# AdaLN layer with convolution, gated recurrence and product-key expert retrieval

A Trainium2 kernel in Tile, and a series of changes to it. Each change is traced through the code, then its result is given.

The kernel runs 1024 tokens in two 512-token chunks through normalisation, a depthwise convolution, a gated recurrence with a carried state, output projections and a product-key expert layer. TensorE multiplies fp32 operands that `split` cuts into F32R high and low parts, while ScalarE and VectorE do the splitting, activations and elementwise work, and DMAs stage intermediates in DRAM tiles. Blocks 3, 6 and 7 fetch their experts by indirect DMA on GpSimd into `gt` tiles, and the other blocks use two passes over all experts in `dense`. `Side` generators interleave background jobs such as `pick`, `gather` and `finish` with the main instruction stream at set rates per `tick()`. Tile derives the semaphores from tile accesses, and each pool's slots bound how far loads run ahead.

## The inputs

The reference program's inputs, by name, type and shape:

~~~text
x: float32 [1, 1024, 1024]
c: float32 [1, 1024]
ada_w: float32 [1, 1024, 6144]
ada_b: float32 [1, 6144]
norm1_g: float32 [1, 1024]
w_in: float32 [1, 1024, 8192]
lb_logits: float32 [2, 1024]
hg_norm_g: float32 [1, 1024]
w_a: float32 [1, 1024, 1024]
conv_w: float32 [1, 31, 1024]
conv_b: float32 [1, 1024]
conv_ln_g: float32 [1, 1024]
conv_ln_b: float32 [1, 1024]
w_b: float32 [1, 1024, 1024]
w_out: float32 [1, 1024, 1024]
norm2_g: float32 [1, 1024]
peer_wq: float32 [1, 1024, 2048]
peer_keys: float32 [1, 8, 2, 128, 128]
peer_u: float32 [1, 16384, 1024]
peer_v: float32 [1, 16384, 1024]
final_g: float32 [1024]
~~~

## The kernel

This version passes the check below. Parts that the changes do not touch are left out, as marked.

~~~python
from collections import deque
from contextlib import ExitStack
from itertools import chain
import numpy as np
import concourse.bass as bass
from concourse import mybir
F32 = mybir.dt.float32
F32R = mybir.dt.float32r
BF16 = mybir.dt.bfloat16
I32 = mybir.dt.int32
U32 = mybir.dt.uint32
AF = mybir.ActivationFunctionType
OP = mybir.AluOpType
AX = mybir.AxisListType
PSUM = bass.MemoryType.PSUM
P = 128
S = 1024
D = 1024
KB = D // P
EPS = 1e-6
TAPS = 31
HALO = TAPS - 1
HEADS = 8
TOPK = 16
NKEYS = 128
T = 512
NB = T // P
CHUNKS = S // T
PASSES = [[0, 1, 2], [4, 5]]
WIDE = 3
GATHERED = [3, 6, 7]
TICKS = [11, 2]
LAST_STEPS = 40
IGRP = 8
TG = 16
LAG = 2
AHEAD = 2
RATE_PICK = 0.82
RATE_GATHER = 0.35
RATE_PICK_END = 1.1
RATE_GATHER_END = 0.25
HASTE = 1.1
HASTE_PICK = 2.0
LATER = 300
SOONER = 300
WEIGHTS = 300
NORM_LATER = 100
TAIL_LATER = 200
REC_BUFS = 2
NORM_RATE = 0.5
NORM_AT = 0
END_WAIT = 12
ACC = 2
REC_RATE = 1.6
GL_BUFS = 4
BEATS = 3
GAT_BUFS = 2
GAT_MORE = 2
VRAW = 2
TAP_RATE = 0.9
ADA_RATE = 0.2
ROWS = [TOPK // (a + 1) for a in range(TOPK)]
NCAND = sum(ROWS)
LEVELS = [64, 32, 16, 8, 4, 2]
NEG = -3.0e38
LBMIN = 2.0 ** -63
SEL = 4
CONST_LATER = 200
ASK_FIRST = 2
ADA_MOD = 1
KEEP = ("w_in", "w_a", "w_out", "wq")
def bcast_row(ap, n):
    return bass.AP(tensor=ap.tensor, offset=ap.offset, ap=[[0, P], [1, n]])
class Side:
    def __init__(self, tc, later):
        self.jobs = []
        self.tc = tc
        self.later = later
    def start(self, gen, rate):
        self.jobs.append([gen, rate, 0.0, 0])
        return self.jobs[-1]
    def step(self, job):
        self.tc.cur_priority += self.later
        idle = next(job[0], self)
        more = idle is not self
        self.tc.cur_priority -= self.later
        job[3] += idle is None
        if not more and job in self.jobs:
            self.jobs.remove(job)
        return more
    def tick(self):
        for job in list(self.jobs):
            job[2] += job[1]
            while job[2] >= 1:
                job[2] -= 1
                if not self.step(job):
                    break
    def drain(self):
        while self.jobs:
            self.step(self.jobs[0])
    def until(self, ready):
        while not ready():
            for job in list(self.jobs):
                self.step(job)
def layer_kernel(tc, a, out):
    def tile_pool(name, bufs, right=False, **kw):
        if right:
            kw["side"] = "right"
        return tc.tile_pool(name=name, bufs=bufs, reuse_waits="tile", **kw)
# ... lines 110 to 112 left out
    def work_taps(n):
        while n and taps:
            f, *args = taps.popleft()
            f(*args)
            n -= 1
    beats, seen = deque(maxlen=BEATS), [0]
    def tick():
        code = nc.cur_bb.bb.instructions
        n = len(code)
        for i in range(n - 1, seen[0] - 1, -1):
            if code[i].engine == mybir.EngineType.DVE:
                beats.append(code[i].name)
                break
        side.tick()
        if len(beats) == BEATS:
            for ins in code[n:]:
                if ins.engine == mybir.EngineType.DVE:
                    tc.add_manual_dep(ins, beats[0], mybir.DependencyInfo(
                        mybir.DependencyClass.NoSync, mybir.DependencyReason.DATA), reason="pace")
        rec.tick()
        norm.tick()
        tail.tick()
        due[0] = min(due[0] + TAP_RATE, 2.0)
        work_taps(int(due[0]))
        due[0] -= int(due[0])
        seen[0] = len(code)
    ctx = ExitStack()
    with ctx:
        def pool(name, bufs, space=None, right=False):
            kw = {"space": space} if space else {}
            if right:
                kw["side"] = "right"
            return ctx.enter_context(tile_pool(name=name, bufs=bufs, **kw))
# ... lines 146 to 149 left out
        spare = [ctx_gps.enter_context(tile_pool(name="gps", bufs=1, space=PSUM, side="right"))]
        turn = [0, 0]
        def bank():
            turn[0] += 1
            return spare[turn[0] % len(spare)].tile([P, 4, P], F32, name="gps")
        def cload(name, shape, dt=F32, where=const):
            t = where.tile(shape, dt, name=name)
            nc.sync.dma_start(t, a[name])
            return t
# ... lines 159 to 166 left out
        lmask = const.tile([P, len(LEVELS) + 1, 64], mybir.dt.int8, name="lmask8")
        with tile_pool(name="mask", bufs=1) as mp:
            nc.vector.tensor_copy(lmask, cload("lmask", [P, len(LEVELS) + 1, 64], I32, mp))
        tc.cur_priority -= CONST_LATER
        meanw = const.tile([P, P], F32, name="meanw")
        nc.vector.memset(meanw, 1.0 / D)
        def rstd_of(ssq, n, scale, tag):
            m = small.tile([P, n], F32, name=tag + "m")
            nc.vector.tensor_scalar(m, ssq, -0.5 * scale, -0.5 * EPS, op0=OP.mult, op1=OP.add)
            t = small.tile([P, n], F32, name=tag + "t")
            r = small.tile([P, n], F32, name=tag + "r")
            ti, ri = t.bitcast(I32), r.bitcast(I32)
            nc.vector.tensor_single_scalar(ti, m.bitcast(I32), 1, op=OP.arith_shift_right)
            nc.vector.tensor_scalar(ri, ti, -1.0, float(0x5F3759DF - (1 << 30) - (1 << 22)), op0=OP.mult, op1=OP.add)
            for _ in range(3):
                nc.vector.tensor_mul(t, m, r)
                nc.vector.tensor_mul(t, t, r)
                nc.vector.scalar_tensor_tensor(r, t, 1.5, r, op0=OP.add, op1=OP.mult)
            return r
        lb = const.tile([P, KB], F32, name="lb")
        lbc = const.tile([P, KB], F32, name="lbc")
        lmx = small.tile([P, KB], F32, name="lmx")
        le = small.tile([P, 2, KB], F32, name="le")
# ... lines 190 to 198 left out
        rows = dram.tile([8, D], F32, name="rows")
        SH1, A1, G1, SH2, A2, G2 = range(6)
        def ada(js, cols=None):
            with tile_pool(name="ada", bufs=2, side="right") as ap_:
                cT = cload("cT", [P, KB], where=ap_)
                cs = ap_.tile([P, KB], F32, name="cs", bufs=1)
                nc.scalar.activation(cs, cT, AF.Sigmoid)
                nc.vector.tensor_mul(cs, cs, cT)
                csd = ap_.tile([P, KB], F32, name="csd", bufs=1)
                nc.vector.tensor_single_scalar(csd, cs, float(D), op=OP.mult)
                csb = ap_.tile([P, KB, P], F32, name="csb", bufs=1)
                nc.vector.tensor_copy(csb, cs[:, :, None].to_broadcast([P, KB, P]))
                for j in js:
# ... lines 212 to 214 left out
                    if not cols:
                        b = ap_.tile([P, 512], F32, name="adab")
                        nc.sync.dma_start(b, bcast_row(a["ada_b"][512 * j:512 * j + 512], 512))
                        if scaled:
                            g = ap_.tile([P, 512], F32, name="adag")
                            nc.sync.dma_start(g, bcast_row(a["norm2_g"][hs], 512))
                    ps = bank().rearrange("p x i -> p (x i)")
                    for kh in range(2):
                        w = ap_.tile([P, 4, 512], F32, name="adaw", bufs=4 if cols else 2)
                        nc.sync.dma_start(w, a["ada_w"][j][:, 4 * kh:4 * kh + 4])
                        for k in range(4):
# ... lines 226 to 228 left out
                            elif x == 0:
                                acc = ap_.tile([P, 512], F32, name="adaa")
# ... lines 231 to 236 left out
                    r = ap_.tile([P, 512], F32, name="adar")
# ... lines 238 to 252 left out
        def row(where, i, name, bufs=1):
            t = where.tile([P, D], F32, name=name, bufs=bufs)
            nc.sync.dma_start(t, bcast_row(rows[i], D))
            return t
        def split(hi, lo, src):
            nc.scalar.activation(hi, src, AF.Copy)
            nc.vector.tensor_sub(lo, src, hi.bitcast(F32))
        def transpose_split(pp, src, hi, lo, b):
            for k0 in range(0, KB, 4):
                ps = pp.tile([P, 4, P], F32, name="hps")
                for k in range(4):
                    nc.tensor.transpose(ps[:, k], src[:, P * (k0 + k):P * (k0 + k + 1)], ident)
                d = (slice(None), slice(k0, k0 + 4), slice(P * b, P * b + P))
                split(hi[d], lo[d], ps)
        h1d = dram.tile([S, D], F32, name="h1d")
        u2d = dram.tile([S, D], F32, name="u2d")
        mbd = dram.tile([P, KB, S], F32, name="mbd")
        sgd = dram.tile([P, KB, S], F32, name="sgd")
        cvd = dram.tile([P, KB, S], F32, name="cvd")
        ogd = dram.tile([P, KB, S], F32, name="ogd")
        u2s = dram.tile([len(PASSES), 2, P, KB, P * WIDE], F32, name="u2s")
        wd = dram.tile([S // TG, P, NKEYS, TG], F32, name="wd")
        ad = dram.tile([NKEYS, P, P * len(PASSES[1])], F32, name="ad")
        GQ, GF, GI, GG, GCA, GCB, GGA, GGB = range(8)
        class Mm:
            def __init__(self, mc, plan):
                self.wp = mc.enter_context(tile_pool(name="wp", bufs=4))
                self.acc = mc.enter_context(tile_pool(name="acc", bufs=ACC, space=PSUM))
                self.hps = mc.enter_context(tile_pool(name="hps", bufs=6 - ACC, space=PSUM))
                spare.append(mc.enter_context(tile_pool(name="gpx", bufs=1, space=PSUM)))
                mc.callback(spare.pop)
                self.plan = deque(plan)
                self.state = mc.enter_context(tile_pool(name="st", bufs=1)).tile([P, HEADS, P], F32, name="state")
# ... lines 286 to 290 left out
            def prepare(self):
                if self.plan:
# ... lines 293 to 295 left out
                    for k in range(2):
                        raw = self.wp.tile([P, 4, 256], F32, name="raw", bufs=2)
                        nc.sync.dma_start(raw, a[name][i][:, 4 * k:4 * k + 4])
                        hi = self.wp.tile([P, 4, 256], F32R, name="whi")
                        lo = self.wp.tile([P, 4, 256], F32R, name="wlo")
                        kept = self.kept.get((name, i, k))
                        if kept is None:
                            split(hi, lo, raw)
                            if (name, i) in self.plan and name in KEEP:
                                self.kept[name, i, k] = dram.tile([P, 4, 256], F32, name=f"{name}{i}lo{k}")
# ... lines 306 to 312 left out
            def weights(self, name, i):
                if not self.ready:
                    self.prepare()
                n, j, r = self.ready.popleft()
                assert (n, j) == (name, i)
                self.ahead = not self.ready
                return r
# ... lines 320 to 329 left out
            def feat(self, w, m, act):
                s = slice(P * m, P * m + P)
                ps = self.acc.tile([P, T], F32, name="acc")
                self.mm3(ps, lambda i, k: w[k // 4][i][:, k % 4, s],
                         lambda i, k: act[i][k] if isinstance(act[i], list) else act[i][:, k], 2)
                return ps
            def halves(self, w, act):
                r = [self.acc.tile([P, T], F32, name="acc") for _ in range(2)]
                for t in (slice(0, T // 2), slice(T // 2, T)):
                    for m in range(2):
                        s = slice(P * m, P * m + P)
                        self.mm3(r[m][:, t], lambda i, k: w[k // 4][i][:, k % 4, s], lambda i, k: act[i][:, k, t], 4)
                return r
            def tok(self, ws, bs, act):
                ps = self.acc.tile([P, 2, 256], F32, name="acc")
                for x, (w, b) in enumerate(zip(ws, bs)):
                    s = slice(P * b, P * b + P)
                    self.mm3(ps[:, x], lambda i, k: act[i][:, k, s], lambda i, k: w[k // 4][i][:, k % 4], 4)
                return ps
        def normed(M, where, raw):
            for b in range(S // P):
                xt = where.tile([P, D], F32, name="xt", bufs=2)
                nc.sync.dma_start(xt, a["x"][P * b:P * b + P])
                xn = where.tile([P, D], F32, name="xn", bufs=2)
                ssq = small.tile([P, 1], F32, name="ssq")
# ... lines 355 to 357 left out
                for k0 in range(0, KB, 4):
                    ps = M.hps.tile([P, 4, P], F32, name="hps")
                    for k in range(4):
                        nc.tensor.transpose(ps[:, k], xn[:, P * (k0 + k):P * (k0 + k + 1)], ident)
                    nc.scalar.activation(raw[:, k0:k0 + 4, P * b:P * b + P], ps, AF.Copy)
        def modulate(raw, u, cols):
            for c in range(CHUNKS):
                for k in range(KB):
                    t = raw[:, k, T * c:T * c + T]
                    nc.vector.tensor_scalar(t, t, cols[A1][:, k:k + 1], cols[SH1][:, k:k + 1],
                                            op0=OP.mult, op1=OP.add)
                    split(u[c][0][:, k], u[c][1][:, k], t)
        def gate(M, where, u, sec, g, dst):
            wg = M.weights("w_in", 4 * sec + g)
            sg = where.tile([P, 2, S], F32, name="sgo")
            for m in range(2):
                for c in range(CHUNKS):
                    nc.scalar.activation(sg[:, m, T * c:T * c + T], M.feat(wg, m, u[c]), AF.Sigmoid)
            nc.sync.dma_start(dst[:, 2 * g:2 * g + 2], sg)
        def conv_in(M, cp, u, g):
            wb = M.weights("w_in", 4 * GCB + g)
            sg = cp.tile([P, 2, S], F32, name="sg")
# ... lines 380 to 383 left out
            for m in range(2):
                while len(taps) > TAPS * (GL_BUFS - 1):
                    work_taps(1)
                gl = cp.tile([P, HALO + S], F32, name="gl", bufs=GL_BUFS)
# ... lines 388 to 394 left out
        def tap(cp, gl, ys, cb, j):
            if j == 0:
                ys.append(cp.tile([P, S], F32, name="y", bufs=2))
# ... lines 398 to 404 left out
        def conv_norm(M, cp, c):
            cv = []
            for k in range(KB):
                cv.append(cp.tile([P, T], F32, name=f"cv{k}"))
                nc.sync.dma_start(cv[k], cvd[:, k, T * c:T * c + T])
            yield
            ps = M.hps.tile([P, T], F32, name="hps")
            for k in range(KB):
                nc.tensor.matmul(ps, meanw, cv[k], start=k == 0, stop=k == KB - 1)
            mean = cp.tile([P, T], F32, name="mean")
            nc.scalar.activation(mean, ps, AF.Copy)
            yield
            ps = M.hps.tile([P, T], F32, name="hps")
            for k in range(KB):
                nc.vector.tensor_sub(cv[k], cv[k], mean)
                sq = cp.tile([P, T], F32, name="sq", bufs=2)
# ... lines 421 to 423 left out
            vv = cp.tile([P, T], F32, name="sq", bufs=2)
# ... lines 425 to 430 left out
            nc.vector.tensor_mul(vv, vv, rs)
            nc.vector.tensor_scalar(vv, vv, -0.5, 1.5, op0=OP.mult, op1=OP.add)
            nc.vector.tensor_mul(rs, rs, vv)
            for k in range(KB):
                y = cv[k]
                nc.vector.scalar_tensor_tensor(y, y, vecs[:, 1, k:k + 1], rs, op0=OP.mult, op1=OP.mult)
                sq = cp.tile([P, T], F32, name="sq", bufs=2)
                nc.scalar.activation(sq, y, AF.Sigmoid, bias=vecs[:, 2, k:k + 1])
                nc.vector.scalar_tensor_tensor(y, y, vecs[:, 2, k:k + 1], sq, op0=OP.add, op1=OP.mult)
                nc.sync.dma_start(cvd[:, k, T * c:T * c + T], y)
                yield
        def parts(where, src, c, name):
            hi, lo = [], []
            raw = [where.tile([P, T], F32, name=name + "lo", bufs=KB + 1) for _ in range(KB)]
            for k in range(KB):
                nc.sync.dma_start(raw[k], src[:, k, T * c:T * c + T])
            for k in range(KB):
                hi.append(where.tile([P, T], F32R, name=f"{name}hi{k}", bufs=1))
                lo.append(where.tile([P, T], F32R, name=name + "lo", bufs=KB + 1))
                split(hi[k], lo[k], raw[k])
            return hi, lo
        def conv_out(M, c):
            with tile_pool(name="co", bufs=2) as cp:
                ch = parts(cp, cvd, c, "ch")
                for g in range(4):
                    wy = M.weights("w_b", g)
                    for m in range(2):
                        d = mbd[:, 2 * g + m, T * c:T * c + T]
                        sg = cp.tile([P, T], F32, name="sgb", bufs=1)
                        nc.sync.dma_start(sg, d)
                        nc.vector.tensor_mul(sg, M.feat(wy, m, ch), sg)
                        nc.sync.dma_start(d, sg)
        def merge(M, where, c, mg):
            ts = slice(T * c, T * c + T)
            with tile_pool(name="mgt", bufs=2, right=not c) as mt:
                og = parts(mt, ogd, c, "og")
                for g in range(4):
                    wy = M.weights("w_a", g)
                    for m in range(2):
                        k = 2 * g + m
                        sg = mt.tile([P, T], F32, name="sg2")
                        nc.sync.dma_start(sg, sgd[:, k, ts])
                        mb = mt.tile([P, T], F32, name="mb")
# ... lines 474 to 477 left out
        def out_norm(M, c, mg, u2):
            with tile_pool(name="on", bufs=2) as mt:
                grow, arow, shrow = (row(mt, v, f"row{v}") for v in (G1, A2, SH2))
                h = mt.tile([P, NB, D], F32, name="h", bufs=1)
                ssq = [small.tile([P, 2], F32, name=f"ssq{b}") for b in range(NB)]
                last = None
                def turn(b, un):
                    transpose_split(M.hps, un, u2[0], u2[1], b)
                    gb = NB * c + b
                    for n, blocks in enumerate(PASSES):
                        if gb in blocks:
                            o = P * blocks.index(gb)
                            for x in range(2):
                                nc.sync.dma_start(u2s[n, x, :, :, o:o + P],
                                                  u2[x][:, :, P * b:P * b + P].bitcast(F32))
                for p in range(2):
                    ws = [M.weights("w_out", 2 * p), M.weights("w_out", 2 * p + 1)]
                    cs = slice(512 * p, 512 * p + 512)
                    for b in range(NB):
                        r = slice(T * c + P * b, T * c + P * b + P)
                        xt = mt.tile([P, 512], F32, name="xr")
# ... lines 499 to 507 left out
                        if p == 1:
                            nc.vector.tensor_add(ssq[b][:, 0:1], ssq[b][:, 0:1], ssq[b][:, 1:2])
                            un = mt.tile([P, D], F32, name="un")
# ... lines 511 to 516 left out
        def project(M, hp, g, u):
            q = hp.tile([P, 2, T], F32, name="q", bufs=2)
# ... lines 519 to 522 left out
            f = hp.tile([P, 2, T], F32, name="f", bufs=2)
# ... lines 524 to 529 left out
            v = hp.tile([P, NB, 256], F32, name="v", bufs=2)
# ... lines 531 to 534 left out
            zg = hp.tile([P, NB, 256], F32, name="zg", bufs=2)
# ... lines 536 to 541 left out
        def recurs(M, hp, c, u, between):
            scanm = hp.tile([P, P], F32, name="scanm")
# ... lines 544 to 553 left out
        def recur(M, hp, g, c, z, scanm):
            q, f = z
            shape = [P, 2, T]
            bc = hp.tile(shape, F32, name="bc")
            e = hp.tile(shape, F32, name="e", bufs=REC_BUFS)
            k = hp.tile(shape, F32, name="k")
# ... lines 560 to 566 left out
            sc = hp.tile([P, 2, NB, P], F32, name="sc")
            def ch(t, m, b):
                return t[:, m, P * b:P * b + P]
            for m in range(2):
                ps = M.hps.tile([P, NB, P], F32, name="hps")
# ... lines 572 to 575 left out
            def place(li, h, ps):
                dst = sc.rearrange("p m b (g x) -> p (m b) g x", x=2 * h)[:, :, :, h:]
                src = ps.rearrange("p m b (g x) -> p (m b) g x", x=h)
                mask = lmask[:, li].rearrange("p (g x) -> p g x", x=h)[:, None].to_broadcast([P, 2 * NB, 64 // h, h])
                nc.vector.copy_predicated(dst, mask, src)
            qk = hp.tile(shape, F32, name="qk", bufs=REC_BUFS)
            pair = qk[:, :, :T // 2]
            def half(t, x):
                return t.rearrange("p m (g x) -> p m g x", x=2)[:, :, :, x]
# ... lines 585 to 587 left out
            ps = M.hps.tile([P, 2, NB, 64], F32, name="hps")
# ... lines 589 to 592 left out
            for li, h in reversed(list(enumerate(LEVELS))):
                e = hp.tile(shape, F32, name="e", bufs=REC_BUFS)
                qk = hp.tile(shape, F32, name="qk", bufs=REC_BUFS)
# ... lines 596 to 603 left out
                ps = M.hps.tile([P, 2, NB, 64], F32, name="hps")
# ... lines 605 to 612 left out
            e = hp.tile(shape, F32, name="e", bufs=REC_BUFS)
            qk = hp.tile(shape, F32, name="qk", bufs=REC_BUFS)
# ... lines 615 to 618 left out
            el = small.tile([P, 2, NB], F32, name="el")
# ... lines 620 to 626 left out
            for m in range(2):
                ps = M.hps.tile([P, NB, P], F32, name="hps")
# ... lines 629 to 635 left out
            o = hp.tile([P, NB, 256], F32, name="o")
            news = [M.hps.tile([P, NB, P], F32, name="hps") for _ in range(2)]
            st = hp.tile(shape, F32, name="e", bufs=REC_BUFS).rearrange("p m (b t) -> p m b t", t=P)
            def vb(m, b):
                return v[:, b, P * m:P * m + P]
            def follow(m, b):
                was = M.state[:, 2 * g + m] if b == 0 else st[:, m, b - 1]
                to = M.state[:, 2 * g + m] if b == NB - 1 else st[:, m, b]
                nc.vector.scalar_tensor_tensor(to, was, el[:, m, b:b + 1], news[m][:, b], op0=OP.mult, op1=OP.add)
# ... lines 645 to 650 left out
            for m in range(2):
                ps = M.hps.tile([P, NB, P], F32, name="hps")
# ... lines 653 to 660 left out
            hrow = hp.tile([P, 256], F32, name="hrow")
# ... lines 662 to 664 left out
            ssq = small.tile([P, 2 * NB], F32, name="hssq")
# ... lines 666 to 672 left out
        def recur_end(M, hp, g, o, c):
            for _ in range(END_WAIT):
                yield
            for m in range(2):
                ps = M.hps.tile([P, NB, P], F32, name="hps")
# ... lines 678 to 680 left out
                og = hp.tile([P, T], F32, name="og")
                nc.scalar.activation(og, ps.rearrange("p b t -> p (b t)"), AF.Copy)
                nc.sync.dma_start(ogd[:, 2 * g + m, T * c:T * c + T], og)
        def topk(vals, idx, src, work):
            nc.vector.max(vals[:, 0:8], src)
            nc.vector.max_index(idx[:, 0:8], vals[:, 0:8], src)
            nc.vector.match_replace(work, vals[:, 0:8], src, NEG)
            nc.vector.max(vals[:, 8:16], work)
            nc.vector.max_index(idx[:, 8:16], vals[:, 8:16], work)
        def ask(M, c, u2):
            with tile_pool(name="ask", bufs=2, side="right") as rt:
                keys = rt.tile([P, 2 * HEADS, NKEYS], F32, name="keys", bufs=1)
                nc.sync.dma_start(keys, a["keysT"])
                sv = [peer.tile([P, 2 * HEADS, TOPK], F32, name=f"sv{b}") for b in range(NB)]
                si = [peer.tile([P, 2 * HEADS, TOPK], mybir.dt.uint16, name=f"si{b}") for b in range(NB)]
                for h in range(HEADS):
                    w = M.weights("wq", h)
                    first = M.halves(w, u2) if h < ASK_FIRST else None
                    for m in range(2):
                        l = 2 * h + m
                        qt = rt.tile([P, T], F32, name="qt")
                        nc.scalar.activation(qt, first[m] if first else M.feat(w, m, u2), AF.Copy)
                        ps = M.hps.tile([P, NB, P], F32, name="hps")
                        for b in range(NB):
                            nc.tensor.matmul(ps[:, b], qt[:, P * b:P * b + P], keys[:, l], start=True, stop=True)
                        st = rt.tile([P, NB, P], F32, name="st")
                        nc.scalar.activation(st, ps, AF.Copy)
                        for b in range(NB):
                            wk = rt.tile([P, P], F32, name="wk")
                            topk(sv[b][:, l], si[b][:, l], st[:, b], wk)
                return {NB * c + b: (sv[b], si[b]) for b in range(NB)}
        def own(b):
            return b if b in GATHERED else b % NB
        def select(sp, b, sv, si):
            n = HEADS * TOPK
            tab = sp.tile([P, 2, TOPK, SEL * TOPK], BF16, name="tab")
            for x in range(2):
                nc.scalar.activation(tab[:, x], tri[:, x, :, None].to_broadcast([P, TOPK, SEL * TOPK]), AF.Copy)
            fi = sp.tile([P, 2 * HEADS, TOPK], BF16, name="fi")
            nc.vector.tensor_copy(fi, si)
            s4 = sv.rearrange("p (h x) k -> p h x k", x=2)
            cand = sp.tile([P, HEADS, NCAND], F32, name="cand")
# ... lines 723 to 732 left out
            ts = sp.tile([P, HEADS, TOPK], F32, name="ts")
            pos = sp.tile([P, HEADS, TOPK], U32, name="pos")
            for h in range(HEADS):
                wk = sp.tile([P, NCAND], F32, name="wk2", bufs=2)
                topk(ts[:, h], pos[:, h], cand[:, h], wk)
                yield
            tx = sp.tile([P, HEADS, TOPK], F32, name="tx")
            nc.vector.tensor_sub(tx, ts, ts[:, :, 0:1].to_broadcast([P, HEADS, TOPK]))
            nc.scalar.activation(ts, tx, AF.Exp)
            pf = sp.tile([P, n], BF16, name="pf")
            nc.vector.tensor_copy(pf, pos.rearrange("p h k -> p (h k)"))
            yield
            ij = peer.tile([P, 2, n], F32, name=f"ij{own(b)}")
            m = SEL * TOPK
            f4 = fi.rearrange("p (h x) k -> p x k h", x=2)
            def rows(v):
                return v[:, None, :].to_broadcast([P, TOPK, m])
            def lookup(dst, one, x, hs):
                ix = sp.tile([P, TOPK, SEL, TOPK], BF16, name="ix")
                nc.scalar.activation(ix, f4[:, x, :, hs, None].to_broadcast([P, TOPK, SEL, TOPK]), AF.Copy)
                ix = ix.rearrange("p a h k -> p a (h k)")
                nc.vector.tensor_mul(ix, one, ix)
                total(dst, ix)
            def total(dst, v):
                for w in (8, 4, 2):
                    nc.vector.tensor_add(v[:, :w], v[:, :w], v[:, w:2 * w])
                nc.vector.tensor_add(dst, v[:, 0], v[:, 1])
            for x in range(HEADS // SEL):
                hs = slice(SEL * x, SEL * x + SEL)
                cs = slice(m * x, m * x + m)
                ge = sp.tile([P, TOPK + 1, m], BF16, name="ge")
                nc.vector.memset(ge[:, TOPK], 0.0)
                nc.vector.tensor_tensor(ge[:, :TOPK], rows(pf[:, cs]), tab[:, 0], op=OP.is_ge)
                one = sp.tile([P, TOPK, m], BF16, name="one")
# ... lines 767 to 769 left out
                col = sp.tile([P, m], BF16, name="col")
# ... lines 771 to 778 left out
            sm = small.tile([P, HEADS], F32, name="sm")
            nc.vector.tensor_reduce(sm, ts, axis=AX.X, op=OP.add)
            nc.vector.reciprocal(sm, sm)
            gate = peer.tile([P, HEADS, TOPK], F32, name=f"gate{own(b)}")
            nc.vector.tensor_mul(gate, ts, sm[:, :, None].to_broadcast([P, HEADS, TOPK]))
            yield
            return ij, gate.rearrange("p h k -> p (h k)")
        def numbers(ij):
            n = HEADS * TOPK
            ei = gats[0].tile([P, n], I32, name="ei", bufs=2)
            ef = gats[0].tile([P, n], F32, name="act", bufs=1)
            nc.vector.scalar_tensor_tensor(ef, ij[:, 0], float(NKEYS), ij[:, 1], op0=OP.mult, op1=OP.add)
            nc.vector.tensor_copy(ei, ef)
            return ei
        def line():
            turn[1] += 1
            return gats[turn[1] % len(gats)].tile([P, D], F32, name="gt")
        def gathered(table, ei, j):
            gt = line()
            nc.gpsimd.indirect_dma_start(out=gt, out_offset=None, in_=a[table],
                                         in_offset=bass.IndirectOffsetOnAxis(ap=ei[:, j:j + 1], axis=0))
            return gt
        def gather_u(b):
            n = HEADS * TOPK
            while b not in picked or not gats:
                yield True
            ij, gate = picked[b]
            ei = number[b] = numbers(ij)
            ut = gats[0].tile([P, D], F32, name="ut", bufs=1)
            nc.sync.dma_start(ut, u2d[P * b:P * b + P])
            act = gats[0].tile([P, n], F32, name="act", bufs=1)
# ... lines 810 to 816 left out
        def gather_v(b):
            y = gats[0].tile([P, D], F32, name="yg", bufs=1)
            ei, w = number[b], picked[b][1]
            for j in range(HEADS * TOPK):
                gt = gathered("peer_v", ei, j)
                if j == 0:
                    nc.vector.tensor_scalar(y, gt, w[:, 0:1], None, op0=OP.mult)
                else:
                    nc.vector.scalar_tensor_tensor(y, gt, w[:, j:j + 1], y, op0=OP.mult, op1=OP.add)
                yield
            while not fin:
                yield True
            nc.vector.tensor_mul(y, y, fin["grow"])
            yield from finish(b, y)
        def spread(sp, b, ij, w):
            ps = bank()
            for x, src in enumerate((ij[:, 0], ij[:, 1], w)):
                nc.tensor.transpose(ps[:, x], src, ident)
            tr = sp.tile([P, 3, P], F32, name="tr")
            nc.vector.tensor_copy(tr, ps[:, :3])
            yield
            hot = out_ = wt = None
            for n in range(P // 4 + 2):
                if out_:
                    ps, c = out_
                    if c % TG == 0:
                        wt = sp.tile([P, NKEYS, TG], F32, name="wt")
                    nc.scalar.activation(wt[:, :, c % TG:c % TG + 4], ps.rearrange("p x i -> p i x"), AF.Copy)
                    if c % TG == TG - 4:
                        nc.sync.dma_start(wd[(P * b + c) // TG], wt)
                    out_ = None
                if hot:
                    oj, oi, c = hot
                    ps = bank()
                    for x in range(4):
                        nc.tensor.matmul(ps[:, x], oj[:, x], oi[:, x], start=True, stop=True)
                    out_, hot = (ps, c), None
                if n < P // 4:
                    oj = sp.tile([P, 4, P], F32, name="oj", bufs=2)
                    oi = sp.tile([P, 4, P], F32, name="oi", bufs=2)
                    for x in range(4):
                        t = 4 * n + x
                        nc.scalar.activation(oj[:, x], iota, AF.Abs, bias=tr[:, 1, t:t + 1], scale=-1.0)
                        nc.vector.tensor_scalar(oi[:, x], iota, tr[:, 0, t:t + 1], tr[:, 2, t:t + 1],
                                                op0=OP.is_equal, op1=OP.mult)
                    nc.scalar.activation(oj, oj, AF.Relu, bias=1.0, scale=-1.0)
                    hot = oj, oi, 4 * n
                if n <= P // 4:
                    yield
            done.add(b)
        done, picked, number, fin, gats = set(), {}, {}, {}, []
        def pick(res):
            sc = ExitStack()
            for c in range(CHUNKS):
                blocks = range(NB * c, NB * c + NB)
                while not res.keys() >= set(blocks):
                    yield True
                sc.close()
                if not c:
                    gats.append(ctx.enter_context(tile_pool(name="gat0", bufs=GAT_BUFS, side="right")))
                for b in sorted(blocks, key=lambda b: (b != GATHERED[c], b)):
                    with tile_pool(name="sel", bufs=1, side="right") as sl:
                        picked[b] = yield from select(sl, b, *res[b])
                if c:
                    gats.append(ctx.enter_context(tile_pool(name="gat1", bufs=GAT_MORE, side="right")))
                sp = sc.enter_context(tile_pool(name="spr", bufs=1, side="right"))
                for b in blocks:
                    if b not in GATHERED:
                        yield from spread(sp, b, *picked[b])
            sc.close()
        def gather():
            for b in GATHERED:
                yield from gather_u(b)
                yield from gather_v(b)
        def dense(fc, gathers):
            n = P * WIDE
            sizes = [P * len(blocks) for blocks in PASSES]
            lag = AHEAD + LAG
            end = len(PASSES) * NKEYS
            yps = fc.enter_context(tile_pool(name="yps", bufs=1, space=PSUM))
            ups = fc.enter_context(tile_pool(name="ups", bufs=1, space=PSUM))
            dp = fc.enter_context(tile_pool(name="dp", bufs=2))
            upc = fc.enter_context(ExitStack())
            up = upc.enter_context(tile_pool(name="up", bufs=2))
            fin["pool"] = dp
            fin["grow"] = row(dp, G2, "g2row")
            fin["fg"] = dp.tile([P, D], F32, name="fg", bufs=1)
            nc.sync.dma_start(fin["fg"], bcast_row(a["final_g"], D))
            raw_u, raw_v, cut_u, cut_v, acts, wg, ag, ws, u2, ys = ({} for _ in range(10))
            late = []
            def cut(pool, raw, name, shape, bufs=2):
                hi = pool.tile(shape, F32R, name=name + "hi", bufs=bufs)
                lo = pool.tile(shape, F32R, name=name + "lo", bufs=bufs)
                split(hi, lo, raw)
                return hi, lo
            def cut_half(s, kh):
                if s < NKEYS:
                    cut_u[s, kh] = cut(up, raw_u[s][:, 4 * kh:4 * kh + 4], "u", [P, 4, P], 4)
            def tokens():
                for kh in range(2):
                    u2[kh] = up.tile([P, 2, 4, sum(sizes)], F32R, name=f"u2{kh}", bufs=1)
                    o = 0
                    for p, m in enumerate(sizes):
                        for x in range(2):
                            nc.sync.dma_start(u2[kh][:, x, :, o:o + m].bitcast(F32),
                                              u2s[p, x, :, 4 * kh:4 * kh + 4, :m])
                        o += m
            def dots(s, p):
                m, off = sizes[p], p * sizes[0]
                ps = ups.tile([P, n], F32, name="ups")
# ... lines 927 to 939 left out
                if p == 0:
                    acts[s] = dp.tile([P, n], F32, name="act", bufs=AHEAD + 2)
                    nc.scalar.activation(acts[s], ps, AF.Gelu)
                else:
                    t = dp.tile([P, m], F32, name="actb")
                    nc.scalar.activation(t, ps[:, :m], AF.Gelu)
                    nc.sync.dma_start(ad[s], t)
            def kept_acts(s):
                i = s % NKEYS
                ag[s // IGRP] = late[0].tile([P, IGRP, sizes[1]], F32, name="agrp")
                nc.sync.dma_start(ag[s // IGRP], ad[i:i + IGRP].rearrange("i p t -> p i t"))
            def weigh(s):
# ... lines 952 to 956 left out
                hi = dp.tile([P, n], F32R, name="whi", bufs=LAG + 1)
                lo = dp.tile([P, n], F32R, name="wlo", bufs=LAG + 1)
                split(hi[:, :m].rearrange("p (b t) -> p b t", t=TG), lo[:, :m].rearrange("p (b t) -> p b t", t=TG), w)
                ws[s] = hi, lo
            def add(s, xs):
                p, i = divmod(s, NKEYS)
                whi, wlo = ws[s]
                vhi, vlo = cut_v[s]
                first, last = i == 0, i == NKEYS - 1
                for x in xs:
                    b = PASSES[p][x]
                    r = slice(P * x, P * x + P)
                    if first:
                        ys[x] = [yps.tile([P, 512], F32, name=f"y{x}{dh}") for dh in range(2)]
                    for dh in range(2):
                        c = slice(512 * dh, 512 * dh + 512)
                        nc.tensor.matmul(ys[x][dh], whi[:, r], vhi[:, c], start=first, stop=False)
                        nc.tensor.matmul(ys[x][dh], whi[:, r], vlo[:, c], start=False, stop=False)
                    for dh in range(2):
                        c = slice(512 * dh, 512 * dh + 512)
                        nc.tensor.matmul(ys[x][dh], wlo[:, r], vhi[:, c], start=False, stop=last)
                    if last:
                        y = fin["pool"].tile([P, D], F32, name="yf", bufs=2)
                        for dh in range(2):
                            c = slice(512 * dh, 512 * dh + 512)
                            nc.vector.tensor_mul(y[:, c], ys[x][dh], fin["grow"][:, c])
                        side.start(finish(b, y), 0.5)
                    else:
                        tick()
                if xs[-1] == len(PASSES[p]) - 1:
                    del ws[s], cut_v[s]
            def close():
                tc.cur_priority -= SOONER
                halves = [slice(512 * dh, 512 * dh + 512) for dh in range(2)]
                steps = [(ws.pop(s), cut_v.pop(s)) for s in range(end - 2, end)]
                for x, b in enumerate(PASSES[-1]):
                    r = slice(P * x, P * x + P)
                    y, h = fin[b]
                    ssq = small.tile([P, 2], F32, name="fssq2")
                    for dh, c in enumerate(halves):
                        for n, ((whi, wlo), (vhi, vlo)) in enumerate(steps):
                            nc.tensor.matmul(ys[x][dh], whi[:, r], vhi[:, c], start=False, stop=False)
                            nc.tensor.matmul(ys[x][dh], whi[:, r], vlo[:, c], start=False, stop=False)
                            nc.tensor.matmul(ys[x][dh], wlo[:, r], vhi[:, c], start=False, stop=n == 1)
                        tick()
                        nc.vector.tensor_mul(y[:, c], ys[x][dh], fin["grow"][:, c])
                        nc.vector.tensor_add(y[:, c], y[:, c], h[:, c])
                        nc.scalar.activation(h[:, c], y[:, c], AF.Square, accum_out=ssq[:, dh:dh + 1])
                    nc.vector.tensor_add(ssq[:, 0:1], ssq[:, 0:1], ssq[:, 1:2])
                    q = rstd_of(ssq[:, 0:1], 1, 1.0 / D, "rs")
                    for c in halves:
                        nc.vector.scalar_tensor_tensor(y[:, c], y[:, c], q, fin["fg"][:, c], op0=OP.mult, op1=OP.mult)
                        nc.sync.dma_start(out[P * b:P * b + P, c], y[:, c])
                tc.cur_priority += SOONER
            tokens()
            for s in range(-IGRP, end + lag):
                if s in (-IGRP, NKEYS):
                    left = 2 * HEADS * TOPK * len(GATHERED) - gathers[3]
                    gathers[1] = (left - LAST_STEPS) / (TICKS[0] * (NKEYS - 4)) * HASTE if s < 0 else (
                        left / (TICKS[1] * (NKEYS - 8)) * HASTE)
                j = s - AHEAD + IGRP - 2
                if 0 <= j < end and j % IGRP == 0:
                    p, i = divmod(j, NKEYS)
                    if i == 0:
                        side.until(lambda: done.issuperset(PASSES[p]))
                    t0, m = P * PASSES[p][0] // TG, sizes[p]
                    wg[j // IGRP] = dp.tile([P, n // TG, IGRP, TG], F32, name="wgrp")
# ... lines 1024 to 1027 left out
                if s == NKEYS:
                    upc.close()
                    late.append(upc.enter_context(tile_pool(name="bp", bufs=2)))
                    kept_acts(s)
                j = s + 4
                if 0 <= j < NKEYS:
                    raw_u[j] = up.tile([P, KB, P], F32, name="uraw", bufs=2)
                    nc.sync.dma_start(raw_u[j], a["peer_uT"][j])
                j = s - lag + 3
                if 0 <= j < end:
                    i = j % NKEYS
                    raw_v[j] = dp.tile([P, D], F32, name="vraw", bufs=VRAW)
                    nc.sync.dma_start(raw_v[j], a["peer_v"][P * i:P * i + P])
# ... lines 1041 to 1043 left out
                j = s - lag + 1
                if 0 <= j < end:
                    cut_v[j] = cut(dp, raw_v.pop(j), "v", [P, D])
                j = s - lag
                blocks = range(len(PASSES[j // NKEYS])) if 0 <= j < end - 2 else []
                if 0 <= s < NKEYS:
                    dots(s, 0)
                if 0 <= s - AHEAD < end:
                    weigh(s - AHEAD)
                if blocks and 0 <= s < NKEYS:
                    add(j, blocks[:2])
                    blocks = blocks[2:]
                if 0 <= s < NKEYS:
                    dots(s, 1)
                if blocks:
                    add(j, blocks)
                if j == end - 16:
                    ep = fc.enter_context(tile_pool(name="end", bufs=1, side="right"))
                    for b in PASSES[-1]:
                        fin[b] = [ep.tile([P, D], F32, name=f"{n_}{b}") for n_ in ("ye", "he")]
                        nc.sync.dma_start(fin[b][1], h1d[P * b:P * b + P])
            close()
        def finish(b, y):
            ht = line()
            nc.sync.dma_start(ht, h1d[P * b:P * b + P])
            yield
            nc.vector.tensor_add(y, y, ht)
            yield
            ssq = small.tile([P, 1], F32, name="fssq")
            nc.scalar.activation(ht, y, AF.Square, accum_out=ssq)
            yield
            r = rstd_of(ssq, 1, 1.0 / D, "rs")
            nc.vector.scalar_tensor_tensor(y, y, r, fin["fg"], op0=OP.mult, op1=OP.mult)
            nc.sync.dma_start(out[P * b:P * b + P], y)
# ... lines 1078 to 1080 left out
        def whole(name, n=4):
            return [(name, g) for g in range(n)]
        heads = plan[16:]
        later = whole("w_a") + whole("w_out") + whole("wq", 8)
        plan += whole("w_b") + later + heads + whole("w_b") + later
        with ExitStack() as mc:
            M = Mm(mc, plan)
            u1p, u0c = mc.enter_context(ExitStack()), ExitStack()
            pools = (u0c.enter_context(tile_pool(name="u0p", bufs=1, side="right")),
                     u1p.enter_context(tile_pool(name="u1p", bufs=1)))
            def tiles(where, names):
                return [where.tile([P, KB, T], F32R, name=n) for n in names]
            u = [tiles(p, ("uhi", "ulo")) for p in pools]
            with tile_pool(name="un", bufs=1) as un:
                raw = un.tile([P, KB, S], F32, name="rawx")
                normed(M, un, raw)
                cols = {v: un.tile([P, KB], F32, name=f"col{v}") for v in (SH1, A1)}
# ... lines 1098 to 1101 left out
            cp = cvc.enter_context(tile_pool(name="cv", bufs=1, side="right"))
# ... lines 1103 to 1107 left out
            def rest(c):
                with tile_pool(name="u2p", bufs=1) as up:
                    u2 = tiles(up, ("u2hi", "u2lo"))
                    with tile_pool(name="mgp", bufs=1) as gp:
# ... lines 1112 to 1117 left out
            u1d = dram.tile([2, P, KB, T], F32, name="u1d")
# ... lines 1119 to 1121 left out
            with tile_pool(name="hg", bufs=1) as hp:
                def between(g):
                    if g == NORM_AT:
                        work_taps(len(taps))
                        cvc.close()
                        cp = u0c.enter_context(tile_pool(name="cn", bufs=1, side="right"))
                        norm.start(chain(conv_norm(M, cp, 0), conv_norm(M, cp, 1)), NORM_RATE)
                        side.start(ada((4, 5, 6, 7, 8, 9, 10, 11)), ADA_RATE)
# ... lines 1130 to 1140 left out
            with tile_pool(name="hg", bufs=1) as hp:
                with tile_pool(name="u1q", bufs=1) as up:
# ... lines 1143 to 1156 left out
def prepare(i):
# ... lines 1158 to 1184 left out
    d["tri"] = np.tile(np.stack([starts, np.arange(TOPK)]).astype(f), (P, 1, 1))
    d["iota"] = np.tile(np.arange(P, dtype=f), (P, 1))
    return {k: np.ascontiguousarray(v) for k, v in d.items()}
def kernel(**inputs):
# ... lines 1189 to 1194 left out
    for name, v in arrays.items():
        args[name] = nc.dram_tensor(f"in_{name}_dram", v.shape, mybir.dt.from_np(v.dtype), kind="ExternalInput").ap()
    out = nc.dram_tensor("out_0_dram", (S, D), F32, kind="ExternalOutput").ap()
# ... lines 1198 to 1202 left out
~~~

## The check

Each version is built for the chip and then run in the instruction-level simulator with its race detector on. The run must end, and the outputs must be finite and agree with the reference within bounds. A version can fail by a data race (a PSUM bank conflict among them), a semaphore race, a deadlock, NaN or inf, wrong values, a read of memory that it has not written, or a refusal by the build. The simulator fills memory that was never written with NaN and refuses most reads of bytes that still belong to an earlier tile. Tile gives a tile its slot at its first write; tiles of one tag take their slots in the order in which the code first writes them, while other ready work may be reordered; a deadlock over slots is found when the kernel is built.

## Change 1, to the kernel above

~~~diff
--- before.py
+++ after.py
@@ -441,13 +441,12 @@
                 yield
         def parts(where, src, c, name):
             hi, lo = [], []
-            raw = [where.tile([P, T], F32, name=name + "lo", bufs=KB + 1) for _ in range(KB)]
             for k in range(KB):
-                nc.sync.dma_start(raw[k], src[:, k, T * c:T * c + T])
+                lo.append(where.tile([P, T], F32R, name=f"{name}lo{k}", bufs=1))
+                nc.sync.dma_start(lo[k].bitcast(F32), src[:, k, T * c:T * c + T])
             for k in range(KB):
                 hi.append(where.tile([P, T], F32R, name=f"{name}hi{k}", bufs=1))
-                lo.append(where.tile([P, T], F32R, name=name + "lo", bufs=KB + 1))
-                split(hi[k], lo[k], raw[k])
+                split(hi[k], lo[k], lo[k].bitcast(F32))
             return hi, lo
         def conv_out(M, c):
             with tile_pool(name="co", bufs=2) as cp:
~~~

`parts` now loads each source block into its own single-buffered `lo` tile and splits it in place, instead of rotating raw and `lo` tiles through one shared tag. Two things are to be checked: whether `split` finishes copying `lo[k]` into `hi[k]` before `tensor_sub` overwrites `lo[k]` with the exact remainder, and whether every `lo{k}` and `hi{k}` slot has just one tile per opening of its pool.

`split(hi[k], lo[k], lo[k].bitcast(F32))` emits two instructions. The ScalarE copy reads `lo[k]` after its load and writes `hi[k]`. The VectorE `tensor_sub` reads `lo[k]` and `hi[k]` and writes `lo[k]`. Since it reads `hi[k]`, it waits for the copy to complete, and with that for the copy's reads of `lo[k]`. The subtraction's output covers exactly its first input, element for element. The Trainium skill (VectorE: DVE Perf Modes) gives `tensor_tensor` no 2-port mode, the mode that makes a partial overlap unsafe, and here input and output coincide. The remainder is therefore taken from the original fp32 values.

`conv_out` opens pool `co` and `merge` opens pool `mgt` on every call, and each calls `parts` once. The names `lo{k}` and `hi{k}` run over k = 0..7 with `bufs=1`, so each of the 16 tags gets one tile per opening and none waits for another. `M.feat` may read all 16 until the pool closes. They take 16 × 2 KB = 32 KB, against (9 + 8) × 2 KB = 34 KB before.

Verdict: it passes the check.

Result: the version passed the check.

## Change 2, on top of change 1

~~~diff
--- before.py
+++ after.py
@@ -54,8 +54,9 @@
 REC_RATE = 1.6
 GL_BUFS = 4
 BEATS = 3
-GAT_BUFS = 2
-GAT_MORE = 2
+GAT_BUFS = 3
+LINES = [0, 1]
+GAT_MORE = 3
 VRAW = 2
 TAP_RATE = 0.9
 ADA_RATE = 0.2
@@ -792,6 +793,13 @@
         def line():
             turn[1] += 1
             return gats[turn[1] % len(gats)].tile([P, D], F32, name="gt")
+        def out_row():
+            t = line()
+            nc.sync.dma_start(t, bcast_row(rows[G2], D))
+            return t
+        def final_row(t):
+            nc.sync.dma_start(t, bcast_row(a["final_g"], D))
+            return t
         def gathered(table, ei, j):
             gt = line()
             nc.gpsimd.indirect_dma_start(out=gt, out_offset=None, in_=a[table],
@@ -823,9 +831,9 @@
                 else:
                     nc.vector.scalar_tensor_tensor(y, gt, w[:, j:j + 1], y, op0=OP.mult, op1=OP.add)
                 yield
-            while not fin:
-                yield True
-            nc.vector.tensor_mul(y, y, fin["grow"])
+            grow = out_row()
+            yield
+            nc.vector.tensor_mul(y, y, grow)
             yield from finish(b, y)
         def spread(sp, b, ij, w):
             ps = bank()
@@ -863,7 +871,7 @@
                 if n <= P // 4:
                     yield
             done.add(b)
-        done, picked, number, fin, gats = set(), {}, {}, {}, []
+        done, picked, number, gats = set(), {}, {}, []
         def pick(res):
             sc = ExitStack()
             for c in range(CHUNKS):
@@ -876,8 +884,6 @@
                 for b in sorted(blocks, key=lambda b: (b != GATHERED[c], b)):
                     with tile_pool(name="sel", bufs=1, side="right") as sl:
                         picked[b] = yield from select(sl, b, *res[b])
-                if c:
-                    gats.append(ctx.enter_context(tile_pool(name="gat1", bufs=GAT_MORE, side="right")))
                 sp = sc.enter_context(tile_pool(name="spr", bufs=1, side="right"))
                 for b in blocks:
                     if b not in GATHERED:
@@ -895,14 +901,11 @@
             yps = fc.enter_context(tile_pool(name="yps", bufs=1, space=PSUM))
             ups = fc.enter_context(tile_pool(name="ups", bufs=1, space=PSUM))
             dp = fc.enter_context(tile_pool(name="dp", bufs=2))
+            gats.append(fc.enter_context(tile_pool(name="gat1", bufs=GAT_MORE)))
             upc = fc.enter_context(ExitStack())
             up = upc.enter_context(tile_pool(name="up", bufs=2))
-            fin["pool"] = dp
-            fin["grow"] = row(dp, G2, "g2row")
-            fin["fg"] = dp.tile([P, D], F32, name="fg", bufs=1)
-            nc.sync.dma_start(fin["fg"], bcast_row(a["final_g"], D))
             raw_u, raw_v, cut_u, cut_v, acts, wg, ag, ws, u2, ys = ({} for _ in range(10))
-            late = []
+            late, ends = [], {}
             def cut(pool, raw, name, shape, bufs=2):
                 hi = pool.tile(shape, F32R, name=name + "hi", bufs=bufs)
                 lo = pool.tile(shape, F32R, name=name + "lo", bufs=bufs)
@@ -975,10 +978,10 @@
                         c = slice(512 * dh, 512 * dh + 512)
                         nc.tensor.matmul(ys[x][dh], wlo[:, r], vhi[:, c], start=False, stop=last)
                     if last:
-                        y = fin["pool"].tile([P, D], F32, name="yf", bufs=2)
+                        y, grow = line(), out_row()
                         for dh in range(2):
                             c = slice(512 * dh, 512 * dh + 512)
-                            nc.vector.tensor_mul(y[:, c], ys[x][dh], fin["grow"][:, c])
+                            nc.vector.tensor_mul(y[:, c], ys[x][dh], grow[:, c])
                         side.start(finish(b, y), 0.5)
                     else:
                         tick()
@@ -990,7 +993,7 @@
                 steps = [(ws.pop(s), cut_v.pop(s)) for s in range(end - 2, end)]
                 for x, b in enumerate(PASSES[-1]):
                     r = slice(P * x, P * x + P)
-                    y, h = fin[b]
+                    y, h = ends[b]
                     ssq = small.tile([P, 2], F32, name="fssq2")
                     for dh, c in enumerate(halves):
                         for n, ((whi, wlo), (vhi, vlo)) in enumerate(steps):
@@ -998,13 +1001,13 @@
                             nc.tensor.matmul(ys[x][dh], whi[:, r], vlo[:, c], start=False, stop=False)
                             nc.tensor.matmul(ys[x][dh], wlo[:, r], vhi[:, c], start=False, stop=n == 1)
                         tick()
-                        nc.vector.tensor_mul(y[:, c], ys[x][dh], fin["grow"][:, c])
+                        nc.vector.tensor_mul(y[:, c], ys[x][dh], ends["grow"][:, c])
                         nc.vector.tensor_add(y[:, c], y[:, c], h[:, c])
                         nc.scalar.activation(h[:, c], y[:, c], AF.Square, accum_out=ssq[:, dh:dh + 1])
                     nc.vector.tensor_add(ssq[:, 0:1], ssq[:, 0:1], ssq[:, 1:2])
                     q = rstd_of(ssq[:, 0:1], 1, 1.0 / D, "rs")
                     for c in halves:
-                        nc.vector.scalar_tensor_tensor(y[:, c], y[:, c], q, fin["fg"][:, c], op0=OP.mult, op1=OP.mult)
+                        nc.vector.scalar_tensor_tensor(y[:, c], y[:, c], q, ends["fg"][:, c], op0=OP.mult, op1=OP.mult)
                         nc.sync.dma_start(out[P * b:P * b + P, c], y[:, c])
                 tc.cur_priority += SOONER
             tokens()
@@ -1057,10 +1060,12 @@
                 if blocks:
                     add(j, blocks)
                 if j == end - 16:
-                    ep = fc.enter_context(tile_pool(name="end", bufs=1, side="right"))
+                    ep = fc.enter_context(tile_pool(name="end", bufs=1))
+                    ends["grow"] = row(ep, G2, "g2row")
+                    ends["fg"] = final_row(ep.tile([P, D], F32, name="fg"))
                     for b in PASSES[-1]:
-                        fin[b] = [ep.tile([P, D], F32, name=f"{n_}{b}") for n_ in ("ye", "he")]
-                        nc.sync.dma_start(fin[b][1], h1d[P * b:P * b + P])
+                        ends[b] = [ep.tile([P, D], F32, name=f"{n_}{b}") for n_ in ("ye", "he")]
+                        nc.sync.dma_start(ends[b][1], h1d[P * b:P * b + P])
             close()
         def finish(b, y):
             ht = line()
@@ -1072,7 +1077,9 @@
             nc.scalar.activation(ht, y, AF.Square, accum_out=ssq)
             yield
             r = rstd_of(ssq, 1, 1.0 / D, "rs")
-            nc.vector.scalar_tensor_tensor(y, y, r, fin["fg"], op0=OP.mult, op1=OP.mult)
+            fg = final_row(line())
+            yield
+            nc.vector.scalar_tensor_tensor(y, y, r, fg, op0=OP.mult, op1=OP.mult)
             nc.sync.dma_start(out[P * b:P * b + P], y)
         res = {}
         plan = [("w_in", 4 * sec + g) for g in range(4) for sec in (GCB, GCA, GGB, GGA)]
~~~

The output-gain row, the final-norm row and the dense result `y` now come from `line()`, with three buffers per gather pool and `gat1` opened inside `dense`. Two things are to be checked: whether each `y` held until `finish` ends leaves slots for the `gt` tiles that `finish` needs, and whether every `line()` call on `gat1` comes before that pool closes.

At s = 131, `add(127, blocks)` runs x = 0, 1, 2 undivided, and its `last` branch has no `tick()`. Six `line()` calls follow one another: y, grow, y, grow, y, grow. `turn[1] % len(gats)` alternates two pools, so all three `y` fall in one pool and fill its three slots. Each slot stays held until its `finish` has stored `y`.

At rate 0.5 the three jobs step together on every second tick: `ht`, `ht`, `ht`, and three steps later `fg`, `fg`, `fg`. Gather calls do not come between if the first pass has spent `left`: it is paced for 1.1 · (left − 40) steps, which covers any `left` of 440 or more, and blocks 6 and 7 alone make 512. Each job's `fg` thus comes three calls after its `ht`, so one of the two needs the `y` pool. The first `ht`, six calls after the first `y`, is in that pool; the third `ht` and the second job's `fg` queue behind it. No `finish` ends without a new slot of that pool, and none of its slots frees before a `finish` ends.

`gat1` is entered on `fc` before the loop, and these calls come from `add` or `tick()` inside it, so the pool is open. The circle closes at the load of `ht`.

Verdict: it deadlocks.

Result: the version deadlocked.

~~~text
DeadlockException: Deadlock detected!
Tile gt_33003 (needed by I-33004, InstDMACopy from kernel.py::1072) is waiting for a slot of tag 'gt' (without tag= or offset=, a tile's tag is its name) of pool 'gat0' (bufs=3); all of that tag's slots are held by gt_32945, gt_32956, gt_32967.
If the tiles on a line above must be live at the same time, raise bufs= for their tag or give some of them another tag.
  line 1204, in kernel: with _tile.TileContext(nc, schedule_with_timeline_sim=True) as tc:
~~~

## Change 3, on top of change 1

~~~diff
--- before.py
+++ after.py
@@ -54,8 +54,9 @@
 REC_RATE = 1.6
 GL_BUFS = 4
 BEATS = 3
-GAT_BUFS = 2
-GAT_MORE = 2
+GAT_BUFS = 3
+LINES = [0, 1]
+GAT_MORE = 3
 VRAW = 2
 TAP_RATE = 0.9
 ADA_RATE = 0.2
@@ -792,6 +793,13 @@
         def line():
             turn[1] += 1
             return gats[turn[1] % len(gats)].tile([P, D], F32, name="gt")
+        def out_row():
+            t = line()
+            nc.sync.dma_start(t, bcast_row(rows[G2], D))
+            return t
+        def final_row(t):
+            nc.sync.dma_start(t, bcast_row(a["final_g"], D))
+            return t
         def gathered(table, ei, j):
             gt = line()
             nc.gpsimd.indirect_dma_start(out=gt, out_offset=None, in_=a[table],
@@ -823,9 +831,9 @@
                 else:
                     nc.vector.scalar_tensor_tensor(y, gt, w[:, j:j + 1], y, op0=OP.mult, op1=OP.add)
                 yield
-            while not fin:
-                yield True
-            nc.vector.tensor_mul(y, y, fin["grow"])
+            grow = out_row()
+            yield
+            nc.vector.tensor_mul(y, y, grow)
             yield from finish(b, y)
         def spread(sp, b, ij, w):
             ps = bank()
@@ -863,7 +871,7 @@
                 if n <= P // 4:
                     yield
             done.add(b)
-        done, picked, number, fin, gats = set(), {}, {}, {}, []
+        done, picked, number, gats = set(), {}, {}, []
         def pick(res):
             sc = ExitStack()
             for c in range(CHUNKS):
@@ -876,8 +884,6 @@
                 for b in sorted(blocks, key=lambda b: (b != GATHERED[c], b)):
                     with tile_pool(name="sel", bufs=1, side="right") as sl:
                         picked[b] = yield from select(sl, b, *res[b])
-                if c:
-                    gats.append(ctx.enter_context(tile_pool(name="gat1", bufs=GAT_MORE, side="right")))
                 sp = sc.enter_context(tile_pool(name="spr", bufs=1, side="right"))
                 for b in blocks:
                     if b not in GATHERED:
@@ -895,14 +901,11 @@
             yps = fc.enter_context(tile_pool(name="yps", bufs=1, space=PSUM))
             ups = fc.enter_context(tile_pool(name="ups", bufs=1, space=PSUM))
             dp = fc.enter_context(tile_pool(name="dp", bufs=2))
+            gats.append(fc.enter_context(tile_pool(name="gat1", bufs=GAT_MORE)))
             upc = fc.enter_context(ExitStack())
             up = upc.enter_context(tile_pool(name="up", bufs=2))
-            fin["pool"] = dp
-            fin["grow"] = row(dp, G2, "g2row")
-            fin["fg"] = dp.tile([P, D], F32, name="fg", bufs=1)
-            nc.sync.dma_start(fin["fg"], bcast_row(a["final_g"], D))
             raw_u, raw_v, cut_u, cut_v, acts, wg, ag, ws, u2, ys = ({} for _ in range(10))
-            late = []
+            late, ends = [], {}
             def cut(pool, raw, name, shape, bufs=2):
                 hi = pool.tile(shape, F32R, name=name + "hi", bufs=bufs)
                 lo = pool.tile(shape, F32R, name=name + "lo", bufs=bufs)
@@ -975,11 +978,11 @@
                         c = slice(512 * dh, 512 * dh + 512)
                         nc.tensor.matmul(ys[x][dh], wlo[:, r], vhi[:, c], start=False, stop=last)
                     if last:
-                        y = fin["pool"].tile([P, D], F32, name="yf", bufs=2)
+                        y, grow = dp.tile([P, D], F32, name="yf"), out_row()
                         for dh in range(2):
                             c = slice(512 * dh, 512 * dh + 512)
-                            nc.vector.tensor_mul(y[:, c], ys[x][dh], fin["grow"][:, c])
-                        side.start(finish(b, y), 0.5)
+                            nc.vector.tensor_mul(y[:, c], ys[x][dh], grow[:, c])
+                        side.start(finish(b, y), 2)
                     else:
                         tick()
                 if xs[-1] == len(PASSES[p]) - 1:
@@ -990,7 +993,7 @@
                 steps = [(ws.pop(s), cut_v.pop(s)) for s in range(end - 2, end)]
                 for x, b in enumerate(PASSES[-1]):
                     r = slice(P * x, P * x + P)
-                    y, h = fin[b]
+                    y, h = ends[b]
                     ssq = small.tile([P, 2], F32, name="fssq2")
                     for dh, c in enumerate(halves):
                         for n, ((whi, wlo), (vhi, vlo)) in enumerate(steps):
@@ -998,13 +1001,13 @@
                             nc.tensor.matmul(ys[x][dh], whi[:, r], vlo[:, c], start=False, stop=False)
                             nc.tensor.matmul(ys[x][dh], wlo[:, r], vhi[:, c], start=False, stop=n == 1)
                         tick()
-                        nc.vector.tensor_mul(y[:, c], ys[x][dh], fin["grow"][:, c])
+                        nc.vector.tensor_mul(y[:, c], ys[x][dh], ends["grow"][:, c])
                         nc.vector.tensor_add(y[:, c], y[:, c], h[:, c])
                         nc.scalar.activation(h[:, c], y[:, c], AF.Square, accum_out=ssq[:, dh:dh + 1])
                     nc.vector.tensor_add(ssq[:, 0:1], ssq[:, 0:1], ssq[:, 1:2])
                     q = rstd_of(ssq[:, 0:1], 1, 1.0 / D, "rs")
                     for c in halves:
-                        nc.vector.scalar_tensor_tensor(y[:, c], y[:, c], q, fin["fg"][:, c], op0=OP.mult, op1=OP.mult)
+                        nc.vector.scalar_tensor_tensor(y[:, c], y[:, c], q, ends["fg"][:, c], op0=OP.mult, op1=OP.mult)
                         nc.sync.dma_start(out[P * b:P * b + P, c], y[:, c])
                 tc.cur_priority += SOONER
             tokens()
@@ -1057,10 +1060,12 @@
                 if blocks:
                     add(j, blocks)
                 if j == end - 16:
-                    ep = fc.enter_context(tile_pool(name="end", bufs=1, side="right"))
+                    ep = fc.enter_context(tile_pool(name="end", bufs=1))
+                    ends["grow"] = row(ep, G2, "g2row")
+                    ends["fg"] = final_row(ep.tile([P, D], F32, name="fg"))
                     for b in PASSES[-1]:
-                        fin[b] = [ep.tile([P, D], F32, name=f"{n_}{b}") for n_ in ("ye", "he")]
-                        nc.sync.dma_start(fin[b][1], h1d[P * b:P * b + P])
+                        ends[b] = [ep.tile([P, D], F32, name=f"{n_}{b}") for n_ in ("ye", "he")]
+                        nc.sync.dma_start(ends[b][1], h1d[P * b:P * b + P])
             close()
         def finish(b, y):
             ht = line()
@@ -1072,7 +1077,9 @@
             nc.scalar.activation(ht, y, AF.Square, accum_out=ssq)
             yield
             r = rstd_of(ssq, 1, 1.0 / D, "rs")
-            nc.vector.scalar_tensor_tensor(y, y, r, fin["fg"], op0=OP.mult, op1=OP.mult)
+            fg = final_row(line())
+            yield
+            nc.vector.scalar_tensor_tensor(y, y, r, fg, op0=OP.mult, op1=OP.mult)
             nc.sync.dma_start(out[P * b:P * b + P], y)
         res = {}
         plan = [("w_in", 4 * sec + g) for g in range(4) for sec in (GCB, GCA, GGB, GGA)]
~~~

The gain and final-norm rows are reloaded through `line()`, `gat1` opens inside `dense`, `yf` stays in `dp`, and dense `finish` jobs run at rate 2. Two things are to be checked: whether the third `yf` gets its slot while its `grow` and the earlier `finish` jobs hold `gt` slots, and whether `rows[G2]` is written before any `out_row` reads it.

`yf` has the two slots of `dp`, so the third one waits until the first or second `finish` has stored its `y`. Three `gt` tiles hang on that third `yf`: its `grow`, its job's `ht` and its job's `fg`. The three jobs run at one rate in list order, so the first two jobs draw their `fg` before the third does. Of these three, only the third `grow` and the third `ht` stand ahead of those, at most two of a pool's three slots, however gather calls shift the pools. Every other `gt` tile is freed by its own reader, and gather tiles wait on no `yf`. The remaining slot therefore turns over, the first `finish` ends, and the third `yf` is written.

`ada` takes 512 columns per `j`, so `rows[G2]` comes from j = 10 and 11. `out_norm` reads `rows[A2]`, j = 8 and 9, before `ask` can supply block 3. `side.drain()` after the first `recurs` runs `ada` to its end before `gather` is even started, so both are written before its first `out_row`. `dense` reads `rows[G2]` no earlier than the version it starts from did. Tile orders each read after the traced writes.

Verdict: it passes the check.

Result: the version passed the check.

## Change 4, on top of change 3

~~~diff
--- before.py
+++ after.py
@@ -792,7 +792,8 @@
             return ei
         def line():
             turn[1] += 1
-            return gats[turn[1] % len(gats)].tile([P, D], F32, name="gt")
+            x = LINES[turn[1] % len(LINES)] if len(gats) > 1 else 0
+            return gats[x].tile([P, D], F32, name="gt")
         def out_row():
             t = line()
             nc.sync.dma_start(t, bcast_row(rows[G2], D))
@@ -978,7 +979,7 @@
                         c = slice(512 * dh, 512 * dh + 512)
                         nc.tensor.matmul(ys[x][dh], wlo[:, r], vhi[:, c], start=False, stop=last)
                     if last:
-                        y, grow = dp.tile([P, D], F32, name="yf"), out_row()
+                        y, grow = line(), out_row()
                         for dh in range(2):
                             c = slice(512 * dh, 512 * dh + 512)
                             nc.vector.tensor_mul(y[:, c], ys[x][dh], grow[:, c])
~~~

The dense result `y` of a pass's last step moves from `dp` to `line()`, which now picks its pool through `LINES`. Two things are to be checked: whether the pool holding the three `y` tiles of the first pass still has a slot for the `ht` and `fg` tiles that `finish` needs to release them, and whether gather tiles written in between can free their slots without those `y` tiles.

At s = 131, `add(127, blocks)` takes x = 0, 1, 2 in one call, and the `last` branch has no `tick()`. Its `line()` calls run y, grow, y, grow, y, grow. `LINES = [0, 1]` alternates, so the three `y` share one pool and fill its three slots, each held until its `finish` stores `y`. At rate 2 the next tick draws `ht`, `ht`, `ht`, and the tick after it `fg`, `fg`, `fg`. Each job's `fg` is three calls after its `ht`, so every job needs one more tile from the `y` pool. The first `ht`, six calls after the first `y`, is that pool's next tile; the third `ht` and the second job's `fg` stand behind it.

A gather tile is read by the gather's own job, so one drawn before the `y` tiles frees its slot without them. None comes between the `ht` and `fg` calls if the first pass, paced for 1.1 · (left − 40) steps, has spent `left`; that pace covers any `left` of 440 or more, and blocks 6 and 7 alone make 512.

The load of `ht` needs a slot held by a `y`, that `y` needs its `finish` to end, and every `finish` needs a slot of this pool. None of its slots can free.

Verdict: it deadlocks.

Result: the version deadlocked.

~~~text
DeadlockException: Deadlock detected!
Tile gt_32995 (needed by I-32996, InstDMACopy from kernel.py::1073) is waiting for a slot of tag 'gt' (without tag= or offset=, a tile's tag is its name) of pool 'gat0' (bufs=3); all of that tag's slots are held by gt_32945, gt_32956, gt_32967.
If the tiles on a line above must be live at the same time, raise bufs= for their tag or give some of them another tag.
  line 1205, in kernel: with _tile.TileContext(nc, schedule_with_timeline_sim=True) as tc:
~~~
